# A change to a kernel

A Trainium2 kernel in Tile for eight cores. Each change is traced through the code before it is run; then its result is given, and at the end why.

## The inputs

From the reference program:

~~~python
D_MODEL = 1024
BATCH = 1
SEQ = 512
DEPTH = 1
PLE_DIM = 256
POOL_GROUPS = 4
POOL_GROUP_DIM = 128
POOL_WINDOWS = (2, 4, 8, 16)
POOL_DIM = POOL_GROUPS * POOL_GROUP_DIM
N_HEADS = 8
N_KV_HEADS = 2
HEAD_DIM = 64
Q_GROUP = N_HEADS // N_KV_HEADS
Q_DIM = N_HEADS * HEAD_DIM
KV_DIM = N_KV_HEADS * HEAD_DIM
WINDOW = 128
ATTN_BLOCK = 128
IN_DIM = POOL_DIM + Q_DIM + 2 * KV_DIM
N_EXPERTS = 64
N_EXPERT_GROUPS = 8
TOPK_GROUPS = 4
TOP_K = 8
EXPERT_DIM = 256
SHARED_DIM = 256
ROUTED_SCALE = 2.5
MOE_BLOCK = 256
EPS = 1e-6
kernel_name = "hybrid_pool_swa_moe_block"
_drawn_inputs = setup_float32
def setup_float32(seed: int = 0) -> dict:
    key = jax.random.key(0)
    ks = jax.random.split(key, 32)
    f32 = jnp.float32
    L, D = DEPTH, D_MODEL
    def nrm(k, shape, fan_in):
        return jax.random.normal(k, shape, f32) * (fan_in ** -0.5)
    def gain(k, shape):
        return 1.0 + 0.05 * jax.random.normal(k, shape, f32)
    return {
        "x": jax.random.normal(ks[0], (BATCH, SEQ, D), f32),
        "p": jax.random.normal(ks[1], (DEPTH, BATCH, SEQ, PLE_DIM), f32),
        "g_mix": gain(ks[2], (L, D)),
        "w_in": nrm(ks[3], (L, D, IN_DIM), D),
        "w_pool_mix": nrm(ks[4], (L, POOL_GROUPS, POOL_GROUP_DIM, POOL_GROUP_DIM), POOL_GROUP_DIM),
        "pool_scale": gain(ks[5], (L, POOL_DIM)),
        "w_branch_a": nrm(ks[6], (L, POOL_DIM, D), POOL_DIM),
        "q_gain": gain(ks[7], (L, HEAD_DIM)),
        "k_gain": gain(ks[8], (L, HEAD_DIM)),
        "attn_sinks": 0.5 * jax.random.normal(ks[9], (L, N_HEADS), f32),
        "w_branch_b": nrm(ks[10], (L, Q_DIM, D), Q_DIM),
        "w_gate": nrm(ks[11], (L, D, 2 * D), D),
        "b_gate": 0.1 * jax.random.normal(ks[12], (L, 2 * D), f32),
        "w_out": nrm(ks[13], (L, D, D), D),
        "g_ffn": gain(ks[14], (L, D)),
        "w_router": nrm(ks[15], (L, D, N_EXPERTS), D),
        "router_bias": 0.01 * jax.random.normal(ks[16], (L, N_EXPERTS), f32),
        "w_exp_gate": nrm(ks[17], (L, N_EXPERTS, D, EXPERT_DIM), D),
        "w_exp_up": nrm(ks[18], (L, N_EXPERTS, D, EXPERT_DIM), D),
        "w_exp_down": nrm(ks[19], (L, N_EXPERTS, EXPERT_DIM, D), EXPERT_DIM),
        "w_sh_gate": nrm(ks[20], (L, D, SHARED_DIM), D),
        "w_sh_up": nrm(ks[21], (L, D, SHARED_DIM), D),
        "w_sh_down": nrm(ks[22], (L, SHARED_DIM, D), SHARED_DIM),
        "g_ple": gain(ks[23], (L, D)),
        "w_ple_gate": nrm(ks[24], (L, D, D), D),
        "w_ple_proj": nrm(ks[25], (L, PLE_DIM, D), PLE_DIM),
        "g_ple_post": gain(ks[26], (L, D)),
    }
def setup_float32(seed=0):
    import zlib
    import numpy as np
    out = dict(_drawn_inputs(seed))
    spreads = {}
    factors = {'g_ple': 8.0, 'g_ple_post': 3.059}
    for name, (base, spread) in spreads.items():
        noise = np.random.default_rng([zlib.crc32(name.encode()), seed]).standard_normal(out[name].shape)
        drawn = base * np.exp(spread * noise) if base else spread * noise
        out[name] = __import__('jax').numpy.asarray(drawn.astype(out[name].dtype))
    for name, factor in factors.items():
        out[name] = (out[name] * factor).astype(out[name].dtype)
    return out
def setup_inputs():
    return {k: jnp.asarray(v).astype(jnp.bfloat16) for k, v in setup_float32(0).items()}
~~~

## The kernel

This version passes the check below.

~~~python
from contextlib import ExitStack
import numpy as np
import ml_dtypes
import concourse.bass as bass
from concourse import mybir
from concourse.replica_groups import get_cc_xor_peer_info
ALL = ("core_a", "core_b", "hbm")
BF = mybir.dt.bfloat16
F32 = mybir.dt.float32
HF = mybir.dt.float16
AF = mybir.ActivationFunctionType
OP = mybir.AluOpType
AX = mybir.AxisListType
DEP = mybir.DependencyInfo(mybir.DependencyClass.Sync, mybir.DependencyReason.DATA)
EPS = 1e-6
CAP = 32
GROUPS = [list(range(8))]
def input_shard_spec():
    return {
        "w_gate": (None, None, "hbm"),
        "b_gate": (None, "hbm"),
        "p": (None, None, ALL, None),
        "w_sh_gate": (None, None, ALL),
        "w_sh_up": (None, None, ALL),
        "w_sh_down": (None, ALL, None),
        "w_exp_gate": (None, ALL, None, None),
        "w_exp_up": (None, ALL, None, None),
        "w_exp_down": (None, ALL, None, None),
    }
def _tables():
    bf = ml_dtypes.bfloat16
    bias = np.zeros((8, 128, 4, 256), np.float32)
    core = np.zeros((8, 128, 260), np.float32)
    q = np.arange(64)[:, None]
    j = np.arange(128)
    for r in range(8):
        tk = np.concatenate([np.where(j < 64, 64 * r + j, 64 * (r ^ 1) + j - 64), 128 * (r // 2 - 1) + j])[None, :]
        dist = 64 * r + q - tk
        ok = (dist >= 0) & (dist < 128) & (tk >= 0)
        for m in range(4):
            for hh in range(2):
                slope = 2.0 ** (-(2 * m + hh + 1))
                bias[r, hh * 64:hh * 64 + 64, m] = np.where(ok, -slope * dist, -1e30)
        t = 64 * r + np.arange(64)
        for g, w in enumerate((2, 4, 8, 16)):
            core[r, :, g * 64:g * 64 + 64] = 1.0 / np.minimum(t + 1, w)
        core[r, :, 256] = r >= 2
        core[r, :, 257] = r % 2
        core[r, :, 258] = 1 - r % 2
        core[r, :, 259] = -(r % 2)
    ph = np.zeros((128, 816), np.float16)
    ph[:, 688:816] = np.tile(np.eye(64), (2, 2))
    ph[:, 0:128] = np.eye(128)
    ph[:, 128:256] = np.triu(np.ones((128, 128)), 1)
    for i in range(128):
        for a in range(4):
            ph[i, 256 + a * 64 + (i % 16) * 4 + a] = 1
    ph[:, 512:544] = np.arange(CAP) - 1000.0
    for h in range(8):
        ph[h, 544 + (h % 2) * 64:544 + (h % 2) * 64 + 64] = 1
        ph[h, 672 + h // 2] = 1
    return dict(bias=bias.astype(bf), core=core, ph=ph)
def kernel(tc, ins, outs):
    nc = tc.nc
    T = {k: nc.inline_tensor(np.ascontiguousarray(v), name="tab_" + k) for k, v in _tables().items()}
    I = {k: v for k, v in ins.items()}
    out = outs[0]
    V, S, G, PE = nc.vector, nc.scalar, nc.gpsimd, nc.tensor
    ET = mybir.EngineType
    with ExitStack() as pools:
        sb = pools.enter_context(tc.tile_pool(name="sb", bufs=1))
        psp = pools.enter_context(tc.tile_pool(name="ps", bufs=8, space=bass.MemoryType.PSUM))
        stage = ExitStack()
        p1 = stage.enter_context(tc.tile_pool(name="p1", bufs=1))
        order = pools.enter_context(tc.manual_schedule(engines={ET.PE, ET.DVE, ET.Activation, ET.SP, ET.Pool}))
        def T_(name, shape, dt=BF, pool=None, **k):
            return (pool or sb).tile(list(shape), dt, name=name, **k)
        def bank(shape, dt=F32):
            return psp.tile(list(shape), dt, name="bank", tag="bank")
        def mm(o, l, r, a, b, **k):
            return PE.matmul(o, lhsT=l, rhs=r, start=a, stop=b, **k)
        def held(load, after):
            if after is not None:
                tc.add_manual_dep(load.ins, after.ins.name, DEP, reason="the exchange takes the DMA engines first")
        ld = nc.sync.dma_start
        hs = [slice(0, 512), slice(512, 1024)]
        x = I["x"][0]
        WA = T_("WA", [128, 16384])
        W8 = T_("W8", [128, 8192], tag="WE")
        win = T_("win", [128, 8, 1280], tag="WB")
        wv = I["w_in"][0].rearrange("(k p) n -> p k n", p=128)
        xp = T_("xp", [128, 1024], tag="xp")
        xo = xp[0:64, :]
        xh = WA[:, 10240:11264]
        zero = WA[:, 9728:10240]
        bias = WA[:, 8192:9216].rearrange("p (m k) -> p m k", m=4)
        wpm = WA[:, 9216:9728].rearrange("p (g d) -> p g d", g=4)
        wg = WA[:, 0:8192].rearrange("p (k n) -> p k n", k=8)
        ha = WA[:, 12288:16384].rearrange("p (a f) -> p a f", a=4)
        rows = T_("rows", [30, 128], pool=p1)
        ph = T_("ph", [128, 816], HF)
        ctab = T_("ctab", [128, 260], F32, pool=p1)
        inv, halo = ctab[:, 0:256].rearrange("p (g t) -> p g t", g=4), ctab[:, 256:257]
        odd, even, nodd = ctab[:, 257:258], ctab[:, 258:259], ctab[:, 259:260]
        id16, id64, tri, iot = ph[:, 0:128], ph[0:64, 0:64], ph[:, 128:256], ph[:, 512:544]
        zst = ph[:, 256:512].rearrange("p (a t) -> p a t", a=4)
        gffn = W8[0:64, 3328:4352]
        wr16 = W8[:, 4352:4864].rearrange("p (k n) -> p k n", k=8)
        rb16 = W8[0:64, 4864:4928]
        sinkc = W8[0:8, 4928:4929]
        ld(out=win[:, 0:2, 512:1280], in_=wv[:, 0:2, 512:1280])
        mhalf = T_("mhalf", [128, 16], F32)
        G.memset(mhalf[:], -0.5)
        ones = T_("ones", [128, 1], F32)
        G.memset(ones[:], 1.0)
        G.memset(zero, 0.0)
        pa = nc.scalar.partition_id()
        S.dma_start(out=xo, in_=x[bass.ds(pa * 64, 64), :])
        pid = nc.sync.partition_id()
        ld(out=xp[64:128, :], in_=x[bass.ds(((pid // 2) * 2 + (pid + 1) % 2) * 64, 64), :])
        ld(out=xh, in_=x[bass.ds(((pid // 2 + 3) % 4) * 128, 128), :])
        scr = T_("scr", [128, 1024])
        S.activation(out=scr[:, 0:16], in_=mhalf[:], func=AF.Square)
        ld(out=ph[:], in_=T["ph"][:, :])
        ld(out=ctab[:], in_=T["core"][bass.ds(pid, 1), :, :].rearrange("o p f -> (o p) f"))
        ld(out=win[:, 2:4, 512:1280], in_=wv[:, 2:4, 512:1280])
        ld(out=win[:, 4:8, 512:1280], in_=wv[:, 4:8, 512:1280])
        ld(out=win[:, :, 0:512], in_=wv[:, :, 0:512])
        ld(out=bias, in_=T["bias"][bass.ds(pid, 1), :, :, :].rearrange("o p m k -> (o p) m k"))
        ld(out=wpm, in_=I["w_pool_mix"][0].rearrange("g c d -> c g d"))
        gv = I["w_gate"][0].rearrange("(k p) n -> p k n", p=128)
        for i in range(2):
            ld(out=wg[:, :, hs[i]], in_=gv[:, :, hs[i]])
        wab = T_("wab", [128, 2, 4, 1024], tag="WD")
        wa, wb = wab[:, 0], wab[:, 1]
        ld(out=wa, in_=I["w_branch_a"][0].rearrange("(k p) n -> p k n", p=128))
        ld(out=wb, in_=I["w_branch_b"][0].rearrange("(k p) n -> p k n", p=128))
        G.dma_start(out=rows[0:8, :], in_=I["g_mix"][0].rearrange("(a b) -> a b", b=128))
        G.dma_start(out=rows[8:16, :], in_=I["b_gate"][0].rearrange("(a b) -> a b", b=128))
        G.dma_start(out=rows[16:20, :], in_=I["pool_scale"][0].rearrange("(a b) -> a b", b=128))
        G.dma_start(out=rows[20:21, :].rearrange("o (i d) -> o i d", i=2), in_=I["q_gain"][:, :].unsqueeze(1).to_broadcast([1, 2, 64]))
        G.dma_start(out=rows[21:22, :].rearrange("o (i d) -> o i d", i=2), in_=I["k_gain"][:, :].unsqueeze(1).to_broadcast([1, 2, 64]))
        G.dma_start(out=rows[22:30, :], in_=I["g_ple"][0].rearrange("(a b) -> a b", b=128))
        G.dma_start(out=sinkc, in_=I["attn_sinks"][0].rearrange("(h o) -> h o", o=1))
        G.dma_start(out=rb16, in_=I["router_bias"][:, :].to_broadcast([64, 64]))
        gall = T_("gall", [128, 2, 8, 64], F32, pool=p1)
        gown, gsend = gall[:, 0], gall[:, 1]
        grecv = T_("grecv", [128, 8, 64], F32, pool=p1)
        ex = ExitStack()
        cc = ex.enter_context(tc.collective(replica_groups=GROUPS, shared_outs=[grecv[:]], sems=1, stream="pair"))
        flag = T_("flag", [1, 4], F32)
        wgu, wdn = {}, {}
        def load_expert(e, t, after=None, parts="gud"):
            gu = t[:, 0:4096].rearrange("p (k n) -> p k n", k=8)
            dn = t[:, 4096:6144].rearrange("p (k n) -> p k n", k=2)
            if "g" in parts:
                held(ld(out=gu[:, :, 0:256], in_=I["w_exp_gate"][0, e].rearrange("(k p) n -> p k n", p=128)), after)
            if "u" in parts:
                held(ld(out=gu[:, :, 256:512], in_=I["w_exp_up"][0, e].rearrange("(k p) n -> p k n", p=128)), after)
            if "d" in parts:
                held(ld(out=dn, in_=I["w_exp_down"][0, e].rearrange("(k p) n -> p k n", p=128)), after)
            wgu[e], wdn[e] = gu, dn
        early = [T_(f"we{e}", [128, 6144]) for e in range(3)]
        def pow_(dst, src):
            P, n = src.shape
            G.tensor_tensor(out=dst, in0=src, in1=mhalf[0:P, 0:n], op=OP.pow)
        def rstd(dst, ss, n):
            V.tensor_scalar(out=dst, in0=ss, scalar1=1.0 / n, scalar2=EPS, op0=OP.mult, op1=OP.add)
            pow_(dst, dst)
        def warm(n, w=zero):
            pz = bank([128, 512])
            for _ in range(n):
                mm(pz[:], w[:, 0:128], zero[0:w.shape[0], :], True, True)
        warm(14)
        st = T_("st", [128, 16], F32)
        xsh = T_("xsh", [128, 1024], HF, pool=p1, tag="t2")
        xso = T_("xso", [128, 1024], HF, pool=p1, tag="t5")
        S.activation(out=scr[:], in_=xp[:], func=AF.Square, accum_out=st[:, 0:1])
        V.scalar_tensor_tensor(out=xsh[:], in0=xh, scalar=1.0, in1=xh, op0=OP.mult, op1=OP.mult, accum_out=st[:, 2:3])
        rstd(st[:, 1:2], st[:, 0:1], 1024)
        rstd(st[:, 3:4], st[:, 2:3], 1024)
        gmix = T_("gmix", [128, 8], F32)
        pc = bank([128, 8])
        mm(pc[:], rows[0:8, :], ph[0:8, 0:8], True, True)
        V.tensor_copy(out=gmix[:], in_=pc[:])
        S.mul(out=xso[:], in_=xp[:], mul=st[:, 1:2])
        V.tensor_scalar(out=xsh[:], in0=xh, scalar1=st[:, 3:4], scalar2=halo, op0=OP.mult, op1=OP.mult)
        hT = T_("hT", [128, 8, 256], HF, pool=p1)
        for i, src in ((1, xsh), (0, xso)):
            pt = bank([128, 8, 128], HF)
            for k in range(8):
                PE.transpose(pt[:, k, :], src[:, k * 128:k * 128 + 128], id16)
            V.tensor_tensor(out=hT[:, :, i * 128:i * 128 + 128], in0=pt[:], in1=gmix[:].unsqueeze(2).to_broadcast([128, 8, 128]), op=OP.mult)
        pkvh = bank([128, 256])
        pkvo = bank([128, 256])
        for k2 in range(2):
            for o, lo in ((pkvh, slice(128, 256)), (pkvo, slice(0, 128))):
                for k in range(4 * k2, 4 * k2 + 4):
                    mm(o[:], hT[:, k, lo], win[:, k, 1024:1280], k == 0, k == 7)
        pq = bank([128, 4, 64])
        for m in range(4):
            for k in range(8):
                mm(pq[:, m, :], win[:, k, 512 + m * 128:640 + m * 128], hT[:, k, 0:64], k == 0, k == 7)
        cols = T_("cols", [128, 30], F32)
        pc = bank([128, 30])
        mm(pc[:], rows[:], ph[0:30, 0:30], True, True)
        ssk = T_("ssk", [128, 2, 2], F32, pool=p1)
        sqh = T_("sqh", [128, 2, 2, 64], F32, pool=p1, tag="t3")
        for i, src in ((1, pkvh), (0, pkvo)):
            S.activation(out=sqh[:, i], in_=src[:, 0:128].rearrange("p (h d) -> p h d", d=64), func=AF.Square)
            V.tensor_reduce(out=ssk[:, i, :], in_=sqh[:, i], axis=AX.X, op=OP.add)
        rstd(ssk[:].rearrange("p a b -> p (a b)"), ssk[:].rearrange("p a b -> p (a b)"), 64)
        sqq = T_("sqq", [128, 4, 64], F32, pool=p1, tag="t6")
        S.activation(out=sqq[:], in_=pq[:], func=AF.Square)
        S.copy(out=cols[:], in_=pc[:])
        vo = T_("vo", [128, 128], HF, pool=p1)
        vh = T_("vh", [128, 128], HF, pool=p1)
        S.copy(out=vo[:], in_=pkvo[:, 128:256])
        S.copy(out=vh[:], in_=pkvh[:, 128:256])
        pss = bank([128, 4])
        for m in range(4):
            for hh in range(2):
                mm(pss[hh * 64:hh * 64 + 64, m:m + 1], sqq[hh * 64:hh * 64 + 64, m, :], ones[hh * 64:hh * 64 + 64, :], True, True)
        rq = T_("rq", [128, 4], F32, pool=p1)
        V.tensor_scalar(out=rq[:], in0=pss[:], scalar1=64 * EPS, scalar2=None, op0=OP.add)
        pow_(rq[:], rq[:])
        qkg = T_("qkg", [128, 1], F32)
        V.tensor_tensor(out=qkg[:], in0=cols[:, 20:21], in1=cols[:, 21:22], op=OP.mult)
        kno = T_("kno", [128, 2, 2, 64], HF, pool=p1)
        knh = T_("knh", [128, 2, 2, 64], HF, pool=p1)
        for i, dst, src in ((1, knh, pkvh), (0, kno, pkvo)):
            V.tensor_tensor(out=dst[:], in0=src[:, 0:128].rearrange("p (h d) -> p h d", d=64).unsqueeze(2).to_broadcast([128, 2, 2, 64]),
                            in1=ssk[:, i, :].unsqueeze(2).unsqueeze(3).to_broadcast([128, 2, 2, 64]), op=OP.mult)
        qT = T_("qT", [128, 4, 64], HF, pool=p1)
        V.tensor_scalar(out=qT[:], in0=pq[:], scalar1=qkg[:], scalar2=None, op0=OP.mult)
        hb = T_("hb", [128, 8], F32, pool=p1)
        V.tensor_scalar(out=hb[:], in0=cols[:, 8:16], scalar1=0.5, scalar2=None, op0=OP.mult)
        kT = T_("kT", [128, 2, 256], HF, pool=p1)
        pu = bank([128, 4, 96])
        hT2 = hT[:].rearrange("p k (i t) -> p k i t", i=2)[:, :, :, 112:128]
        def pool_in(gs):
            for g in gs:
                for k in range(8):
                    mm(pu[:, g, 0:64], win[:, k, g * 128:g * 128 + 128], hT[:, k, 0:64], k == 0, k == 7)
                for k in range(8):
                    mm(pu[:, g, 64:96].rearrange("p (i t) -> p i t", i=2), win[:, k, g * 128:g * 128 + 128], hT2[:, k], k == 0, k == 7)
        pool_in(range(2))
        pt = bank([128, 2, 256], HF)
        for kv in range(2):
            for i, src in ((1, knh), (0, kno)):
                PE.transpose(pt[:, kv, i * 128:i * 128 + 128], src[:, kv, :, :].rearrange("p a b -> p (a b)"), id16)
        S.copy(out=kT[:, 0, :], in_=pt[:, 0, :])
        V.tensor_copy(out=kT[:, 1, :], in_=pt[:, 1, :])
        sel32 = T_("sel32", [8, 132], F32, pool=p1)
        sk32 = T_("sk32", [8, 1], F32, pool=p1)
        sel4 = T_("sel4", [8, 4], F32, pool=p1)
        G.tensor_copy(out=sel32[:], in_=ph[0:8, 544:676])
        G.tensor_copy(out=sk32[:], in_=sinkc)
        G.tensor_scalar(out=sel4[:], in0=sel32[:, 128:132], scalar1=sk32[:], scalar2=None, op0=OP.mult)
        idb = T_("idb", [128, 128])
        G.tensor_copy(out=idb[:], in_=id16)
        id32 = T_("id32", [64, 64], F32)
        G.tensor_copy(out=id32[:], in_=id64)
        pair = T_("pair", [128, 128], F32)
        G.tensor_copy(out=pair[:], in_=ph[:, 688:816])
        sc = T_("sc", [128, 4, 256], F32, pool=p1, tag="t4")
        mx = T_("mx", [128, 4], F32, pool=p1)
        nmx = T_("nmx", [128, 4], F32, pool=p1)
        den = T_("den", [128, 4], F32, pool=p1)
        es = T_("es", [128, 4], F32, pool=p1)
        pr = T_("pr", [128, 4, 256], HF, pool=p1, tag="t1")
        prb = T_("prb", [128, 4, 256], HF, pool=p1)
        pS = [bank([128, 2, 256]) for _ in range(2)]
        for m in range(4):
            for hh in range(2):
                mm(pS[m // 2][hh * 64:hh * 64 + 64, m % 2, :], qT[hh * 64:hh * 64 + 64, m, :], kT[hh * 64:hh * 64 + 64, m // 2, :], True, True)
        psk = bank([128, 4])
        mm(psk[:], sel32[:, 0:128], sel4[:], True, True)
        nsink = T_("nsink", [128, 4], F32, pool=p1)
        V.tensor_scalar(out=nsink[:], in0=psk[:], scalar1=-1.0, scalar2=None, op0=OP.mult)
        pool_in(range(2, 4))
        u = T_("u", [128, 4, 80], F32, pool=p1)
        ut = T_("ut", [128, 4, 32], F32, pool=p1)
        S.copy(out=u[:, :, 16:80], in_=pu[:, :, 0:64])
        S.copy(out=ut[:], in_=pu[:, :, 64:96])
        for half in range(2):
            h2 = slice(2 * half, 2 * half + 2)
            for m in (2 * half, 2 * half + 1):
                V.scalar_tensor_tensor(out=sc[:, m, :], in0=pS[half][:, m % 2, :], scalar=rq[:, m:m + 1], in1=bias[:, m, :], op0=OP.mult, op1=OP.add)
            V.tensor_reduce(out=mx[:, h2], in_=sc[:, h2, :], axis=AX.X, op=OP.max)
            V.scalar_tensor_tensor(out=nmx[:, h2], in0=mx[:, h2], scalar=-1.0, in1=nsink[:, h2], op0=OP.mult, op1=OP.min)
            for m in (2 * half, 2 * half + 1):
                S.activation(out=pr[:, m, :], in_=sc[:, m, :], func=AF.Exp, bias=nmx[:, m:m + 1], accum_out=den[:, m:m + 1])
        V.tensor_tensor(out=es[:], in0=nmx[:], in1=nsink[:], op=OP.subtract)
        S.activation(out=es[:], in_=es[:], func=AF.Exp)
        G.tensor_scalar(out=ut[:, :, 16:32], in0=ut[:, :, 16:32], scalar1=even, scalar2=None, op0=OP.mult)
        G.tensor_scalar(out=ut[:, :, 0:16], in0=ut[:, :, 0:16], scalar1=odd, scalar2=None, op0=OP.mult)
        G.tensor_tensor(out=u[:, :, 0:16], in0=ut[:, :, 0:16], in1=ut[:, :, 16:32], op=OP.add)
        sD = [T_(f"s{i}", [128, 4, 80], F32, pool=p1) for i in range(4)]
        prev = u
        for lv in range(4):
            d = 1 << lv
            lo = (2 << lv) - 1
            G.tensor_tensor(out=sD[lv][:, lv:, lo:80], in0=prev[:, lv:, lo:80], in1=prev[:, lv:, lo - d:80 - d], op=OP.add)
            prev = sD[lv]
        pm = T_("pm", [128, 4, 64], F32, pool=p1)
        for g in range(4):
            G.tensor_tensor(out=pm[:, g, :], in0=sD[g][:, g, 16:80], in1=inv[:, g, :], op=OP.mult)
        pmb = T_("pmb", [128, 4, 64], HF, pool=p1)
        G.tensor_tensor(out=pmb[:], in0=pm[:], in1=u[:, :, 16:80], op=OP.subtract)
        for h in range(2):
            pg = bank([128, 4, 128])
            for m in range(4):
                for k in range(8):
                    mm(pg[:, m, :], wg[:, k, (h * 4 + m) * 128:(h * 4 + m) * 128 + 128], hT[:, k, 0:128], k == 0, k == 7)
            for m in range(4):
                S.activation(out=gall[:, :, h * 4 + m, :], in_=pg[:, m, :].rearrange("p (i t) -> p i t", i=2), func=AF.Tanh,
                             scale=0.5, bias=hb[:, h * 4 + m:h * 4 + m + 1])
        for arm in tc.SwitchCoreId([ET.Pool], n=128):
            peer = get_cc_xor_peer_info(arm.logical, 1, node_id_4=arm.node_id_4)
            cc.remote_dma(grecv[:], gsend, remote_sem=cc.sems[0], pid=peer.peer_pid, routing_id=peer.peer_routing_id, dma_engine_mask=peer.peer_dma_mask)
        sent = G.memset(flag[:, 0:1], 0.0)
        cc.wait_inc(cc.sems[0], 16, acquire=[grecv[:]])
        ex.close()
        wrT = T_("wrT", [8, 8, 64], HF)
        swT = T_("swT", [64, 64], HF)
        ex = ExitStack()
        cc = ex.enter_context(tc.collective(replica_groups=GROUPS, shared_outs=[ha, wrT[:]], sems=2))
        opened = G.memset(flag[:, 1:2], 0.0)
        ld(out=gffn, in_=I["g_ffn"][:, :].to_broadcast([64, 1024]))
        wo = T_("wo", [128, 8, 1024], tag="WC")
        ov = I["w_out"][0].rearrange("(k p) n -> p k n", p=128)
        ld(out=wo[:, :, 0:256], in_=ov[:, :, 0:256])
        held(ld(out=wo[:, :, 256:512], in_=ov[:, :, 256:512]), sent)
        ld(out=wo[:, :, 512:768], in_=ov[:, :, 512:768])
        ld(out=wo[:, :, 768:1024], in_=ov[:, :, 768:1024])
        ld(out=wr16, in_=I["w_router"][0].rearrange("(k p) n -> p k n", p=128))
        load_expert(0, early[0][:], opened)
        W7 = T_("W7", [128, 10240], tag="WB")
        wsgu = W7[:, 0:512].rearrange("p (k n) -> p k n", k=8)
        wsd = W7[:, 512:1536]
        ld(out=wsgu[:, :, 0:32], in_=I["w_sh_gate"][0].rearrange("(k p) n -> p k n", p=128))
        ld(out=wsgu[:, :, 32:64], in_=I["w_sh_up"][0].rearrange("(k p) n -> p k n", p=128))
        for a in range(4):
            ld(out=wsd[a * 32:a * 32 + 32, :], in_=I["w_sh_down"][0])
        V.tensor_tensor(out=den[:], in0=den[:], in1=es[:], op=OP.add)
        V.reciprocal(out=den[:], in_=den[:])
        for m in range(4):
            V.tensor_scalar(out=prb[:, m, :], in0=pr[:, m, :], scalar1=den[:, m:m + 1], scalar2=None, op0=OP.mult)
        warm(4, hT[:, 0, :])
        pTh = T_("pTh", [128, 4, 128], HF, pool=p1)
        pTo = T_("pTo", [128, 4, 128], HF, pool=p1)
        pt = bank([128, 4, 128], HF)
        pt2 = bank([128, 4, 128], HF)
        for m in range(4):
            PE.transpose(pt[:, m, :], prb[:, m, 128:256], id16)
            PE.transpose(pt2[:, m, :], prb[:, m, 0:128], id16)
        V.tensor_copy(out=pTh[:], in_=pt[:])
        S.copy(out=pTo[:], in_=pt2[:])
        pX = bank([128, 4, 64])
        for g in range(4):
            mm(pX[:, g, :], wpm[:, g, :], pmb[:, g, :], True, True)
        xT = T_("xT", [128, 4, 64], HF, pool=p1)
        V.tensor_tensor(out=xT[:], in0=pX[:], in1=cols[:, 16:20].unsqueeze(2).to_broadcast([128, 4, 64]), op=OP.mult)
        pA = bank([128, 4, 64])
        for m in range(4):
            for hh in range(2):
                kv = m // 2
                o = pA[hh * 64:hh * 64 + 64, m, :]
                mm(o, vh[:, kv * 64:kv * 64 + 64], pTh[:, m, hh * 64:hh * 64 + 64], True, False)
                mm(o, vo[:, kv * 64:kv * 64 + 64], pTo[:, m, hh * 64:hh * 64 + 64], False, True)
        aT = T_("aT", [128, 4, 64], HF, pool=p1)
        V.tensor_copy(out=aT[:], in_=pA[:])
        py = []
        for w, a in ((wa, xT), (wb, aT)):
            p = bank([128, 8, 64])
            for m in range(8):
                for k in range(4):
                    mm(p[:, m, :], w[:, k, m * 128:m * 128 + 128], a[:, k, :], k == 0, k == 3)
            py.append(p)
        warm(8, aT[:].rearrange("p a b -> p (a b)"))
        gt = T_("gt", [128, 16, 64], F32, pool=p1)
        gd = T_("gd", [128, 8, 64], F32, pool=p1, tag="t3")
        mg = T_("mg", [128, 2, 512], F32, pool=p1, tag="t4")
        V.tensor_tensor(out=gd[:], in0=grecv[:], in1=gown, op=OP.subtract)
        V.scalar_tensor_tensor(out=gt[:, 0:8, :], in0=gd[:], scalar=odd, in1=gown, op0=OP.mult, op1=OP.add)
        V.scalar_tensor_tensor(out=gt[:, 8:16, :], in0=gd[:], scalar=nodd, in1=grecv[:], op0=OP.mult, op1=OP.add)
        for h in range(2):
            V.scalar_tensor_tensor(out=mg[:, h, :].rearrange("p (a b) -> p a b", b=64), in0=gt[:, h * 8:h * 8 + 8, :], scalar=1.0, in1=py[h][:], op0=OP.add, op1=OP.mult)
        mT = T_("mT", [128, 8, 64], HF, pool=p1, tag="t5")
        V.tensor_tensor(out=mT[:].rearrange("p a b -> p (a b)"), in0=mg[:, 0, :], in1=mg[:, 1, :], op=OP.add)
        wr = T_("wr", [128, 8, 64], F32, pool=p1, tag="t2")
        G.tensor_copy(out=wr[:], in_=wr16)
        rb = T_("rb", [64, 64], F32, pool=p1)
        G.tensor_copy(out=rb[:], in_=rb16)
        x1 = T_("x1", [64, 1024], F32)
        xg1 = T_("xg1", [64, 1024], F32, tag="h2")
        xgT = T_("xgT", [128, 8, 64], F32, pool=p1, tag="t1")
        send = T_("send", [64, 1024], tag="send")
        cs = [slice(0, 512), slice(512, 768), slice(768, 1024)]
        po = []
        for c in cs:
            p = bank([64, c.stop - c.start])
            for k in range(8):
                mm(p[:], mT[:, k, :], wo[:, k, c], k == 0, k == 7)
            po.append(p)
        p32 = [bank([128, 4, 64]) for _ in range(2)]
        for i, c in enumerate(cs):
            V.scalar_tensor_tensor(out=x1[:, c], in0=po[i][:], scalar=0.5, in1=xp[0:64, c], op0=OP.mult, op1=OP.add)
            S.activation(out=scr[0:64, c], in_=x1[:, c], func=AF.Square, accum_out=st[0:64, 4 + i:5 + i])
            V.tensor_tensor(out=xg1[:, c], in0=x1[:, c], in1=gffn[:, c], op=OP.mult)
            for k in range(c.start // 128, c.stop // 128):
                PE.transpose(p32[k // 4][:, k % 4, :], xg1[:, k * 128:k * 128 + 128], id32[:])
            if i == 0:
                V.tensor_scalar(out=st[0:64, 4:5], in0=st[0:64, 4:5], scalar1=1024 * EPS, scalar2=None, op0=OP.add)
            if i == 1:
                V.tensor_tensor(out=st[0:64, 4:5], in0=st[0:64, 4:5], in1=st[0:64, 5:6], op=OP.add)
        V.tensor_scalar(out=st[0:64, 6:7], in0=st[0:64, 6:7], scalar1=st[0:64, 4:5], scalar2=1.0 / 1024, op0=OP.add, op1=OP.mult)
        pow_(st[0:64, 6:7], st[0:64, 6:7])
        V.tensor_copy(out=xgT[:, 0:4, :], in_=p32[0][:])
        plg = bank([64, 64])
        S.mul(out=send[:, hs[0]], in_=xg1[:, hs[0]], mul=st[0:64, 6:7])
        V.tensor_scalar(out=send[:, hs[1]], in0=xg1[:, hs[1]], scalar1=st[0:64, 6:7], scalar2=None, op0=OP.mult)
        V.tensor_copy(out=xgT[:, 4:8, :], in_=p32[1][:])
        V.tensor_scalar(out=st[0:64, 7:8], in0=st[0:64, 6:7], scalar1=-1.0, scalar2=None, op0=OP.mult)
        for k in range(8):
            mm(plg[:], xgT[:, k, :], wr[:, k, :], k == 0, k == 7)
        if True:
            inc0 = cc.remote_dma_broadcast_einops(ha, send[:], remote_sem=cc.sems[0], repeat="R (p a) f -> S (R p) a f", sizes=dict(a=4))
            trig = G.memset(flag[:, 2:3], 0.0)
            load_expert(1, early[1][:], trig, "gu")
            s_ = T_("s_", [64, 64], F32, pool=p1)
            S.activation(out=s_[:], in_=plg[:], func=AF.Exp, scale=st[0:64, 7:8])
            V.tensor_scalar(out=s_[:], in0=s_[:], scalar1=1.0, scalar2=None, op0=OP.add)
            V.reciprocal(out=s_[:], in_=s_[:])
            ch = T_("ch", [64, 64], F32, pool=p1)
            V.tensor_tensor(out=ch[:], in0=s_[:], in1=rb[:], op=OP.add)
            g8 = T_("g8", [64, 8, 8], F32, pool=p1)
            for g in range(8):
                V.max(out=g8[:, g, :], in_=ch[:, g * 8:g * 8 + 8])
            gs = T_("gs", [64, 8], F32)
            V.tensor_tensor(out=gs[:], in0=g8[:, :, 0], in1=g8[:, :, 1], op=OP.add)
            t4 = T_("t4_", [64, 8], F32)
            V.max(out=t4[:], in_=gs[:])
            V.memset(t4[:, 4:8], -2e38)
            rk = T_("rk", [64, 8], F32)
            V.match_replace(out=rk[:], in_to_replace=t4[:], in_values=gs[:], imm_value=1e38)
            V.tensor_scalar(out=rk[:], in0=rk[:], scalar1=5e37, scalar2=-1e30, op0=OP.is_lt, op1=OP.mult)
            mc = T_("mc", [64, 8, 8], F32, pool=p1)
            V.tensor_tensor(out=mc[:], in0=ch[:].rearrange("p (a b) -> p a b", b=8), in1=rk[:].unsqueeze(2).to_broadcast([64, 8, 8]), op=OP.add)
            mcf = mc[:].rearrange("p a b -> p (a b)")
            t8 = T_("t8", [64, 8], F32)
            V.max(out=t8[:], in_=mcf)
            mr = T_("mr", [64, 64], F32, pool=p1)
            V.match_replace(out=mr[:], in_to_replace=t8[:], in_values=mcf, imm_value=-3e38)
            V.scalar_tensor_tensor(out=mr[:], in0=mr[:], scalar=-2e38, in1=s_[:], op0=OP.is_lt, op1=OP.mult, accum_out=st[0:64, 8:9])
            V.tensor_scalar(out=st[0:64, 8:9], in0=st[0:64, 8:9], scalar1=1e-20, scalar2=None, op0=OP.add)
            V.reciprocal(out=st[0:64, 9:10], in_=st[0:64, 8:9])
            sw = T_("sw", [64, 64], HF)
            V.tensor_scalar(out=sw[:], in0=mr[:], scalar1=st[0:64, 9:10], scalar2=2.5, op0=OP.mult, op1=OP.mult)
            warm(12, send[:])
            pw = bank([64, 64], HF)
            PE.transpose(pw[:], sw[:], id64)
            V.tensor_copy(out=swT[:], in_=pw[:])
            inc1 = cc.remote_dma_broadcast_einops(wrT[:], swT[:], remote_sem=cc.sems[1], rearrange="R (S e) t -> S e R t", sizes=dict(e=8))
            trig = G.memset(flag[:, 3:4], 0.0)
            cc.wait_inc(cc.sems[0], inc0, acquire=[ha])
            cc.wait_inc(cc.sems[1], inc1, acquire=[wrT[:]])
            ex.close()
        stage.close()
        p2 = pools.enter_context(tc.tile_pool(name="p2", bufs=1, reuse_waits="tile"))
        W6 = T_("W6", [128, 8192], tag="WD")
        gpost, prow = W6[:, 6144:6656], W6[0:64, 6656:6912]
        WC = T_("WCx", [128, 8192], tag="WC")
        load_expert(1, early[1][:], trig, "d")
        load_expert(2, early[2][:], trig)
        load_expert(3, W7[:, 4096:10240], trig)
        load_expert(4, WA[:, 0:6144], trig)
        load_expert(5, WA[:, 6144:12288], trig)
        load_expert(6, W6[:, 0:6144], trig)
        load_expert(7, WC[:, 0:6144], trig)
        wpp = WC[:, 6144:8192].rearrange("p (k n) -> p k n", k=2)
        ld(out=prow, in_=I["p"][0, 0, :, :])
        for h in range(2):
            ld(out=gpost[h * 64:h * 64 + 64, :], in_=I["g_ple_post"][:, hs[h]].to_broadcast([64, 512]))
        ld(out=wpp, in_=I["w_ple_proj"][0].rearrange("(k p) n -> p k n", p=128))
        wpg = T_("wpg", [128, 8, 1024], tag="WE")
        gw = I["w_ple_gate"][0].rearrange("(k p) n -> p k n", p=128)
        for h in range(2):
            ld(out=wpg[:, :, hs[h]], in_=gw[:, :, hs[h]])
        h2T = T_("h2T", [128, 4, 8, 128], pool=p2, tag="od")
        pSh = []
        def shared_in(a):
            pt = bank([128, 8, 128], BF)
            for k in range(8):
                PE.transpose(pt[:, k, :], ha[:, a, k * 128:k * 128 + 128], idb[:])
            if a % 2:
                S.copy(out=h2T[:, a], in_=pt[:])
            else:
                V.tensor_copy(out=h2T[:, a], in_=pt[:])
        def shared_mid():
            for i in range(2):
                p = bank([128, 128])
                for a in range(4):
                    for k in range(8):
                        mm(p[a * 32:a * 32 + 32, :], wsgu[:, k, i * 32:i * 32 + 32], h2T[:, a, k, :], k == 0, k == 7, tile_position=(0, a * 32))
                pSh.append(p)
            ths = T_("ths", [128, 128], F32, pool=p2)
            S.activation(out=ths[:], in_=pSh[0][:], func=AF.Tanh, scale=0.5)
            V.scalar_tensor_tensor(out=ths[:], in0=ths[:], scalar=1.0, in1=pSh[0][:], op0=OP.add, op1=OP.mult)
            V.scalar_tensor_tensor(out=ats[:], in0=ths[:], scalar=0.5, in1=pSh[1][:], op0=OP.mult, op1=OP.mult)
        ats = T_("ats", [128, 128], HF, pool=p2)
        shared_in(0)
        shared_in(1)
        pw = bank([128, 4, 8])
        wv4 = wrT[:].rearrange("e r (p a) -> e (r p) a", a=4)
        for a in range(4):
            mm(pw[:, a, :], wv4[:, :, a], ph[0:8, 0:8], True, True)
        mk = T_("mk", [128, 32], HF, pool=p2)
        V.tensor_scalar(out=mk[:], in0=pw[:].rearrange("p a e -> p (a e)"), scalar1=0.0, scalar2=None, op0=OP.is_gt)
        ppos = bank([128, 32])
        mm(ppos[:], tri, mk[:], True, True)
        wc = T_("wc", [128, 4, 8], F32, pool=p2)
        S.copy(out=wc[:], in_=pw[:])
        pos = T_("pos", [128, 4, 8], F32, pool=p2)
        V.scalar_tensor_tensor(out=pos[:].rearrange("p a e -> p (a e)"), in0=mk[:], scalar=-1000.0, in1=ppos[:], op0=OP.mult, op1=OP.add)
        oh = T_("oh", [128, 4, 8, CAP], pool=p2)
        ow = T_("ow", [128, 8, 4, CAP], HF, pool=p2)
        def onehot(e0, n):
            V.tensor_tensor(out=oh[:, :, e0:e0 + n, :], in0=iot.unsqueeze(1).unsqueeze(1).to_broadcast([128, 4, n, CAP]),
                            in1=pos[:, :, e0:e0 + n].unsqueeze(3).to_broadcast([128, 4, n, CAP]), op=OP.is_equal)
        y = T_("y", [128, 8, 1024], pool=p2)
        xg = y[:].rearrange("p e (k s) -> p k e s", k=8)
        def gather(e0, n):
            per = 4 // n
            for kk in range(0, 8, per):
                pg = bank([128, per, 4, n * CAP])
                for i in range(per):
                    for a in range(4):
                        k = kk + i
                        mm(pg[:, i, a, :], ha[:, a, k * 128:k * 128 + 128], oh[:, a, e0:e0 + n, :].rearrange("p e c -> p (e c)"), True, True)
                for i in range(per):
                    dst = xg[:, kk + i, e0:e0 + n, :].rearrange("p e (a c) -> p e a c", a=4)
                    src = pg[:, i].rearrange("p a (e c) -> p e a c", c=CAP)
                    if (kk + i) % 2 == 0:
                        S.copy(out=dst, in_=src)
                    else:
                        V.tensor_copy(out=dst, in_=src)
        def gate_up(e):
            pH = bank([128, 4, 128])
            for m in range(4):
                for k in range(8):
                    mm(pH[:, m, :], wgu[e][:, k, m * 128:m * 128 + 128], xg[:, k, e, :], k == 0, k == 7)
            return pH
        def swish(pH):
            th = p2.tile([128, 2, 128], F32, name="th", tag="th", bufs=2)
            S.activation(out=th[:], in_=pH[:, 0:2, :], func=AF.Tanh, scale=0.5)
            V.scalar_tensor_tensor(out=th[:], in0=th[:], scalar=1.0, in1=pH[:, 0:2, :], op0=OP.add, op1=OP.mult)
            at = p2.tile([128, 2, 128], BF, name="at", tag="at", bufs=2)
            V.scalar_tensor_tensor(out=at[:], in0=th[:], scalar=0.5, in1=pH[:, 2:4, :], op0=OP.mult, op1=OP.mult)
            return at
        def down(e, at):
            for h in range(2):
                pY = bank([128, 512])
                for f in range(2):
                    mm(pY[:], at[:, f, :], wdn[e][:, f, hs[h]], f == 0, f == 1)
                if h == 0:
                    S.copy(out=y[:, e, 0:512], in_=pY[:])
                else:
                    V.tensor_copy(out=y[:, e, 512:1024], in_=pY[:])
        x1b = T_("x1b", [64, 2, 1024], pool=p2)
        onehot(0, 2)
        shared_in(2)
        gather(0, 2)
        shared_in(3)
        onehot(2, 2)
        pH = gate_up(0)
        gather(2, 2)
        onehot(4, 4)
        for a in range(4):
            G.tensor_tensor(out=ow[:, :, a, :], in0=oh[:, a, :, :], in1=wc[:, a, :].unsqueeze(2).to_broadcast([128, 8, CAP]), op=OP.mult)
        at = swish(pH)
        pH = gate_up(1)
        down(0, at)
        at = swish(pH)
        gather(4, 4)
        shared_mid()
        sT = T_("sT", [128, 8, 128], HF, pool=p2)
        for e in range(2, 8):
            pH = gate_up(e)
            down(e - 1, at)
            at = swish(pH)
            if e == 3:
                pt = bank([128, 8, 128], HF)
                for i in range(8):
                    PE.transpose(pt[:, i, :], ow[:, i, :, :].rearrange("p a c -> p (a c)"), id16)
                S.copy(out=sT[:], in_=pt[:])
            if e == 6:
                S.copy(out=x1b[:, 0, :], in_=x1[:])
                V.tensor_tensor(out=x1b[:, 1, :], in0=x1[:], in1=x1b[:, 0, :], op=OP.subtract)
        sp = T_("sp", [128, 8], F32)
        pp = T_("pp", [128, 512], F32, pool=p2, tag="x1b2")
        od = T_("od", [128, 2, 4, 512], pool=p2)
        rv = T_("rv", [128, 2, 4, 512], pool=p2, tag="rv")
        with tc.collective(replica_groups=GROUPS, shared_outs=[rv[:]], sems=2) as cc:
            incs = []
            def scatter(pO, h, es):
                for e in es:
                    for a in range(4):
                        r = slice(a * 32, a * 32 + 32)
                        l, m = (sT[r, e - 1, :], y[r, e - 1, hs[h]]) if e else (ats[r, :], wsd[r, hs[h]])
                        mm(pO[a][:], l, m, e == 0, e == 8, tile_position=(a * 32, 0))
            for h in range(2):
                pO = [bank([128, 512]) for _ in range(4)]
                scatter(pO, h, range(8))
                if h == 0:
                    down(7, at)
                scatter(pO, h, range(8, 9))
                for a in range(4):
                    if a % 2:
                        S.copy(out=od[:, h, a, :], in_=pO[a][:])
                    else:
                        V.tensor_copy(out=od[:, h, a, :], in_=pO[a][:])
                incs.append(cc.remote_dma_broadcast_einops(rv[:, h], od[:, h], remote_sem=cc.sems[h], rearrange="R (S p) a n -> S (R p) a n", sizes=dict(p=16)))
            for h in range(2):
                cc.wait_inc(cc.sems[h], incs[h], acquire=[rv[:, h]])
        hp = [slice(0, 64), slice(64, 128)]
        p2x = bank([128, 512])
        for i in range(2):
            for h in range(2):
                mm(p2x[hp[h], :], id64, x1b[:, i, hs[h]], i == 0, False, tile_position=(0, h * 64))
        pT = T_("pT", [128, 2, 64], HF)
        pm_ = bank([128, 512])
        for k in range(2):
            mm(pm_[:, k * 64:k * 64 + 64], prow[:, k * 128:k * 128 + 128], id64, True, True)
        S.copy(out=pT[:].rearrange("p k t -> p (k t)"), in_=pm_[:, 0:128])
        pP = bank([128, 512])
        for k in range(2):
            for h in range(2):
                mm(pP[hp[h], :], pT[:, k, :], wpp[:, k, hs[h]], k == 0, k == 1, tile_position=(0, h * 64))
        S.activation(out=scr[:, 0:512], in_=pP[:], func=AF.Square, accum_out=sp[:, 0:1])
        warm(3)
        mm(pm_[:, 128:129], pair[:], sp[:, 0:1], True, True)
        V.tensor_scalar(out=sp[:, 1:2], in0=pm_[:, 128:129], scalar1=4.0 / 1024, scalar2=4 * EPS, op0=OP.mult, op1=OP.add)
        pow_(sp[:, 1:2], sp[:, 1:2])
        V.tensor_tensor(out=pp[:], in0=pP[:], in1=gpost, op=OP.mult)
        oa = early[0][:, 0:4096].rearrange("p (r c f) -> p r c f", r=8, c=2)
        x2b = T_("x2b", [128, 512], tag="send")
        xrT = T_("xrT", [128, 4, 2, 64])
        tg = T_("tg", [128, 512], F32, tag="h2")
        cs = [slice(0, 256), slice(256, 512)]
        with tc.collective(replica_groups=GROUPS, shared_outs=[oa], sems=2, stream="out") as cc:
            for h in range(2):
                for a in range(4):
                    mm(p2x[hp[h], :], zst[:, a, :], rv[:, h, a, :], False, a == 3, tile_position=(0, h * 64))
            warm(2)
            S.copy(out=x2b[:], in_=p2x[:])
            S.activation(out=scr[:, 0:512], in_=p2x[:], func=AF.Square, accum_out=sp[:, 2:3])
            pXT = bank([128, 4, 2, 64])
            for j in range(4):
                mm(pXT[:, j].rearrange("p h t -> p (h t)"), x2b[:, j * 128:j * 128 + 128], id16, True, True)
            warm(2)
            gple = cols[:, 22:30].rearrange("p (h j) -> p j h", h=2)
            V.tensor_tensor(out=xrT[:], in0=pXT[:], in1=gple.unsqueeze(3).to_broadcast([128, 4, 2, 64]), op=OP.mult)
            mm(pm_[:, 129:130], pair[:], sp[:, 2:3], True, True)
            V.tensor_scalar(out=sp[:, 4:5], in0=pm_[:, 129:130], scalar1=4.0 / 1024, scalar2=4 * EPS, op0=OP.mult, op1=OP.add)
            pow_(sp[:, 4:5], sp[:, 4:5])
            for c in range(2):
                pG = bank([128, 256])
                for j in range(4):
                    for i in range(2):
                        k = i * 4 + j
                        for h in range(2):
                            mm(pG[hp[h], :], xrT[:, j, i, :], wpg[:, k, h * 512 + c * 256:h * 512 + c * 256 + 256], j + i == 0, j + i == 4 and j == 3, tile_position=(0, h * 64))
                S.activation(out=tg[:, cs[c]], in_=pG[:], func=AF.Tanh, scale=sp[:, 4:5])
                V.scalar_tensor_tensor(out=tg[:, cs[c]], in0=tg[:, cs[c]], scalar=1.0, in1=pp[:, cs[c]], op0=OP.add, op1=OP.mult)
                V.scalar_tensor_tensor(out=oa[:, 0, c, :], in0=tg[:, cs[c]], scalar=sp[:, 1:2], in1=p2x[:, cs[c]], op0=OP.mult, op1=OP.add)
                for arm in tc.SwitchCoreId([ET.Pool], n=128):
                    r = arm.logical % 8
                    if r:
                        to = get_cc_xor_peer_info(arm.logical, r, node_id_4=arm.node_id_4)
                        cc.remote_dma(oa[:, r, c, :], oa[:, 0, c, :], remote_sem=cc.sems[c],
                                      pid=to.peer_pid, routing_id=to.peer_routing_id, dma_engine_mask=to.peer_dma_mask)
                    else:
                        n = sum(bin(get_cc_xor_peer_info(arm.logical + i, i, node_id_4=arm.node_id_4).peer_dma_mask).count("1") for i in range(1, 8))
                        cc.wait_entry_barrier(synchronizes=[oa[:, :, c, :]])
                        cc.wait_inc(cc.sems[c], n, acquire=[oa[:, :, c, :]])
                for h in range(2):
                    (S if h and c else nc.sync).dma_start(out=out[0].rearrange("(r t) f -> t r f", t=64)[:, :, h * 512 + c * 256:h * 512 + c * 256 + 256], in_=oa[hp[h], :, c, :])
        stage.close()
~~~

## The check

Each version is built for the chip and then run in the instruction-level simulator with its race detector on. The run must end, and the outputs must be finite and agree with the reference within bounds. A version can fail by a data race, a semaphore race, a deadlock, NaN or inf, wrong values, a read of memory that it has not written, or a refusal by the build. The simulator fills memory that was never written with NaN and refuses most reads of bytes that still belong to an earlier tile. Tile gives a tile its slot at its first write; tiles of one tag take their slots in the order in which the code first writes them, while other ready work may be reordered; a deadlock over slots is found when the kernel is built. The race detector takes semaphore waits and drains, with what follows from them, as order. Queue order serves between TensorE's matmuls and transposes, except in the row-tile case below; on another engine it does not order a compute instruction's write after an earlier compute instruction's read, whatever the distance. It also counts as data races, when nothing orders them, two engines on one PSUM bank and 32-partition quadrant, reads included; two matmuls from different row tiles of one tiling mode into one bank and quadrant; and two Pool instructions in which different Q7 cores both read or both write the same 16 partitions, the cores being counted from each operand's start partition. A wait on an engine's compute instruction covers its earlier compute instructions. Most reads of SBUF or PSUM bytes last written under another tensor's name are refused, padding included.

## Change 1, to the kernel above

~~~diff
--- before.py
+++ after.py
@@ -48,7 +48,8 @@
         core[r, :, 257] = r % 2
         core[r, :, 258] = 1 - r % 2
         core[r, :, 259] = -(r % 2)
-    ph = np.zeros((128, 816), np.float16)
+    ph = np.zeros((128, 817), np.float16)
+    ph[:, 816] = 1
     ph[:, 688:816] = np.tile(np.eye(64), (2, 2))
     ph[:, 0:128] = np.eye(128)
     ph[:, 128:256] = np.triu(np.ones((128, 128)), 1)
@@ -98,7 +99,7 @@
         wg = WA[:, 0:8192].rearrange("p (k n) -> p k n", k=8)
         ha = WA[:, 12288:16384].rearrange("p (a f) -> p a f", a=4)
         rows = T_("rows", [30, 128], pool=p1)
-        ph = T_("ph", [128, 816], HF)
+        ph = T_("ph", [128, 817], HF)
         ctab = T_("ctab", [128, 260], F32, pool=p1)
         inv, halo = ctab[:, 0:256].rearrange("p (g t) -> p g t", g=4), ctab[:, 256:257]
         odd, even, nodd = ctab[:, 257:258], ctab[:, 258:259], ctab[:, 259:260]
@@ -509,6 +510,27 @@
             S.activation(out=ths[:], in_=pSh[0][:], func=AF.Tanh, scale=0.5)
             V.scalar_tensor_tensor(out=ths[:], in0=ths[:], scalar=1.0, in1=pSh[0][:], op0=OP.add, op1=OP.mult)
             V.scalar_tensor_tensor(out=ats[:], in0=ths[:], scalar=0.5, in1=pSh[1][:], op0=OP.mult, op1=OP.mult)
+        yo = early[0][:, 0:4096].rearrange("p (h a n) -> p h a n", h=2, a=4)
+        thx = T_("thx", [128, 2, 128], F32, pool=p2)
+        atx = T_("atx", [128, 2, 128], pool=p2)
+        wov = T_("wov", [128, 4, 8], F32, pool=p2)
+        def dense(pH, pY):
+            V.scalar_tensor_tensor(out=wov[:], in0=pos[:], scalar=CAP - 1000.5, in1=wc[:], op0=OP.is_gt, op1=OP.mult)
+            V.memset(yo, 0.0)
+            kept = dict(wgu), dict(wdn)
+            for e in range(8):
+                load_expert(e, early[1][:])
+                for a in range(4):
+                    for m in range(4):
+                        for k in range(8):
+                            mm(pH[:, m, :], wgu[e][:, k, m * 128:m * 128 + 128], h2T[:, a, k, :], k == 0, k == 7)
+                    swish(pH, (thx, atx))
+                    for h in range(2):
+                        for f in range(2):
+                            mm(pY[:], atx[:, f, :], wdn[e][:, f, hs[h]], f == 0, f == 1)
+                        V.scalar_tensor_tensor(out=yo[:, h, a, :], in0=pY[:], scalar=wov[:, a, e:e + 1], in1=yo[:, h, a, :], op0=OP.mult, op1=OP.add)
+            wgu.update(kept[0])
+            wdn.update(kept[1])
         ats = T_("ats", [128, 128], HF, pool=p2)
         shared_in(0)
         shared_in(1)
@@ -524,6 +546,8 @@
         S.copy(out=wc[:], in_=pw[:])
         pos = T_("pos", [128, 4, 8], F32, pool=p2)
         V.scalar_tensor_tensor(out=pos[:].rearrange("p a e -> p (a e)"), in0=mk[:], scalar=-1000.0, in1=ppos[:], op0=OP.mult, op1=OP.add)
+        pcnt = bank([1, 32])
+        mm(pcnt[:], ph[:, 816:817], mk[:], True, True)
         oh = T_("oh", [128, 4, 8, CAP], pool=p2)
         ow = T_("ow", [128, 8, 4, CAP], HF, pool=p2)
         def onehot(e0, n):
@@ -552,11 +576,11 @@
                 for k in range(8):
                     mm(pH[:, m, :], wgu[e][:, k, m * 128:m * 128 + 128], xg[:, k, e, :], k == 0, k == 7)
             return pH
-        def swish(pH):
-            th = p2.tile([128, 2, 128], F32, name="th", tag="th", bufs=2)
+        def swish(pH, pool=None):
+            th = p2.tile([128, 2, 128], F32, name="th", tag="th", bufs=2) if pool is None else pool[0]
             S.activation(out=th[:], in_=pH[:, 0:2, :], func=AF.Tanh, scale=0.5)
             V.scalar_tensor_tensor(out=th[:], in0=th[:], scalar=1.0, in1=pH[:, 0:2, :], op0=OP.add, op1=OP.mult)
-            at = p2.tile([128, 2, 128], BF, name="at", tag="at", bufs=2)
+            at = p2.tile([128, 2, 128], BF, name="at", tag="at", bufs=2) if pool is None else pool[1]
             V.scalar_tensor_tensor(out=at[:], in0=th[:], scalar=0.5, in1=pH[:, 2:4, :], op0=OP.mult, op1=OP.mult)
             return at
         def down(e, at):
@@ -571,6 +595,10 @@
         x1b = T_("x1b", [64, 2, 1024], pool=p2)
         onehot(0, 2)
         shared_in(2)
+        cnt = T_("cnt", [1, 1], F32, pool=p2)
+        V.tensor_reduce(out=cnt[:], in_=pcnt[:], axis=AX.X, op=OP.max)
+        over = T_("over", [1, 1], mybir.dt.int32, pool=p2)
+        V.tensor_scalar(out=over[:], in0=cnt[:], scalar1=-float(CAP), scalar2=0.0, op0=OP.add, op1=OP.max)
         gather(0, 2)
         shared_in(3)
         onehot(2, 2)
@@ -595,6 +623,11 @@
                 for i in range(8):
                     PE.transpose(pt[:, i, :], ow[:, i, :, :].rearrange("p a c -> p (a c)"), id16)
                 S.copy(out=sT[:], in_=pt[:])
+            if e == 5:
+                full = nc.values_load(over[:], engines=[ET.PE, ET.DVE, ET.Activation, ET.SP, ET.Pool], min_val=0, max_val=128 - CAP)
+                dH, dY = bank([128, 4, 128]), bank([128, 512])
+                with tc.If(full > 0, preferred_fallthrough_block=False):
+                    dense(dH, dY)
             if e == 6:
                 S.copy(out=x1b[:, 0, :], in_=x1[:])
                 V.tensor_tensor(out=x1b[:, 1, :], in0=x1[:], in1=x1b[:, 0, :], op=OP.subtract)
@@ -621,6 +654,8 @@
                         S.copy(out=od[:, h, a, :], in_=pO[a][:])
                     else:
                         V.tensor_copy(out=od[:, h, a, :], in_=pO[a][:])
+                with tc.If(full > 0, preferred_fallthrough_block=False):
+                    V.tensor_tensor(out=od[:, h], in0=od[:, h], in1=yo[:, h], op=OP.add)
                 incs.append(cc.remote_dma_broadcast_einops(rv[:, h], od[:, h], remote_sem=cc.sems[h], rearrange="R (S p) a n -> S (R p) a n", sizes=dict(p=16)))
             for h in range(2):
                 cc.wait_inc(cc.sems[h], incs[h], acquire=[rv[:, h]])
~~~

### Trace

1. The hunks, in order.
 - `_tables`: `ph` goes from 816 to 817 columns; column 816 is all ones.
 - The SBUF tile `ph` becomes `[128, 817]` fp16.
 - New view `yo` over `early[0][:, 0:4096]`; new p2 tiles `thx`, `atx`, `wov`; new function `dense`, which reloads `early[1]`.
 - New bank `pcnt` `[1, 32]`, with one matmul.
 - `swish` takes an optional pair of tiles.
 - New `cnt` and `over` (int32), two Vector instructions.
 - At `e == 5`: `values_load` on five engines, banks `dH` and `dY`, and an `If` around `dense`.
 - In the final scatter: an `If` around `od += yo`, ahead of each broadcast.

2. Table width. `ld(out=ph[:], in_=T["ph"][:, :])` has 817 columns on both sides. Old slices end at 816 and keep their offsets. Column 816 starts at byte 1632, a multiple of the 2-byte element. The one load fills all 817 columns before any matmul reads them. Closed.

3. Space. Tiles in `sb`, in bytes per partition with 32-byte padding: WA 32768, WE 16384, WB 20480, xp 2048, ph 1664 (was 1632), WD 16384, WC 16384, three experts 36864, scr 2048, x1 4096, h2 4096, send 2048. These sum to 155264. The small ones (mhalf 64, ones 32, flag 32, st 64, gmix 32, cols 128, qkg 32, idb 256, id32 256, pair 512, wrT 1024, swT 128, four of 32, sw 128, sp 32, pT 256, xrT 1024) sum to 4128. Total 159392.
 p2: od/h2T 8192, ths 512, ats 256, mk 64, wc 128, pos 128, oh 2048, ow 2048, y 16384, th 2048, at 1024, x1b 4096, sT 2048, x1b2 2048, rv 8192, in all 49216. New: thx 1024, atx 512, wov 128, cnt 32, over 32, in all 1728. p2 becomes 50944.
 159392 + 50944 = 210336. The Trainium skill's SBUF page gives 224 KiB active less 16 KiB scratch, about 208 KiB = 212992. About 2656 bytes remain. p1, about 48000, is smaller than p2 and is closed before p2 opens. The sum fits, tightly.

4. Count matmul. `mm(pcnt[:], ph[:, 816:817], mk[:], True, True)`: stationary `[128, 1]`, moving `[128, 32]`, both fp16, output `[1, 32]` fp32 in its own bank. `mk` was written by Vector and already feeds `ppos`. The output is the number of selected tokens per (a, e). Vector reads it after `shared_in(2)`. Can its bank block others? `pcnt` is read by an instruction that needs only `pcnt`; of the next banks, the one for `shared_in(2)` comes before the read in Vector's order and those of `gather(0, 2)` after it. No cycle.

5. The overflow value. `cnt` is the maximum over 32 columns. `over = max(cnt - 32, 0)`; its int32 output takes an exact integer. A count is at most 128, so `over` is at most 96 = `128 - CAP`. Both inputs are written before they are read: `cnt` by the reduce, `over` by the next Vector instruction. The reduce has one PSUM input, and neither instruction has two SBUF inputs.

6. Does `dense` select the tokens that the one-hot drops? `pos = -1000*mk + ppos`, and `tri` is strictly upper, so a selected token gets rank - 1000. `iot` is c - 1000 for c = 0..31, so rank 32 and above has no slot. `pos > CAP - 1000.5 = -968.5`: rank 31 gives -969, false; rank 32 gives -968, true. An unselected token has pos >= 0, true, but `wc` is 0 there. `wov` is therefore the weight of dropped tokens only. Shapes match: pos and wc are both `[128, 4, 8]`.

7. Row mapping. `yo[p, h, a]` comes from `h2T[:, a, k, :]`, whose columns are the partitions of `ha[:, a]`. `pO[a]` has rows given by the columns of `sT`, which are the partitions of `ow[:, e, a, :]`. Same (p, a). The scale agrees as well: `swish` multiplies by 0.5 in both paths, and the weight is `wc` in both.

8. Is `early[0]` free when `yo` is zeroed? Expert 0 is read by `gate_up(0)` and `down(0, at)`, both before the `e` loop. `yo` covers 0:4096; no later expert uses it. After the loop `oa` views the same tile; `yo` is last read in the `h == 1` block, before the collective "out" is opened. The new read waits on local work only, so the ready signal for `oa` gains no wait on a peer. Same tensor name throughout, so the bytes do not change owner.

9. Is `early[1]` free? `down(1)` runs at `e == 2`, as `down(e - 1, at)`. The block comes at `e == 5`, after `gate_up(5)` and `down(4)`. Inside, trip e = 0 loads expert 0 into `early[1]`, e = 7 the last; each load follows the previous trip's PE reads by Tile's WAR tracking. `wgu` and `wdn` are replaced during tracing for all eight and then restored from `kept`, so `gate_up(6)` and `gate_up(7)` still read W6 and WC. Without that restoration they would read the wrong weights; the two `update` lines close it.

10. Is `h2T` alive? It has tag "od" in p2, shared with `od`, bufs 1. `dense` reads it at `e == 5`; `od` is first written in the scatter, later. All four parts were filled by `shared_in(0..3)`. Closed.

11. PSUM in `dense`. `dH` has four accumulation groups one after another in one bank, each finished before the next begins; nothing is left open when bits are cleared. `dY` is rewritten after Vector has read it, through Tile's dependency. `dH` is read by Scalar, then by Vector through `thx`, so not both at once. Slots: 8 banks, and at this point all but the pH of expert 5 are being drained by earlier reads; `dH` and `dY` wait only on instructions written before them.

12. Operands in `dense`. `wov[:, a, e:e + 1]` is an fp32 scalar; `in0` is PSUM and `in1` SBUF, one PSUM input. `yo` is read and written in place at the same addresses. `atx` and `wdn` are bf16 on both sides. Nothing touches PSUM from Pool.

13. Control flow. All five engines load `full`, and Tile treats an `If` as a unit. If the block is skipped, is something read unwritten? `yo` is read only under the same `full > 0`, so zeroing and reading go together. Every other reader uses tiles written outside. When skipped, `od` goes out as before. Does Pool hold up a peer? Pool waits for `over`, which depends on the first exchange, already awaited by `wait_inc`. Cores may take different branches; remote sends lie outside both blocks, so increment counts stay equal.
 SP had already issued every expert and PLE load above, so its wait on `over` delays no weight that `over` needs.

14. How the builder balances semaphores across a skipped block containing DMAs is not in the printed lines; Tile owns those semaphores.

15. Weighing. No fault was found. The riskiest access is the overwriting of `early[0]` and `early[1]`, closed by `down(e - 1, at)` having consumed expert 1 at `e == 2` and by `wgu.update(kept[0])`. What remains is the narrow SBUF margin and the conditional blocks' handling by the builder. The forecast is that the version passes, with a refusal by the build as the main alternative.

Verdict before the run: it passes the check (chance of passing: 75 in 100).

### Result

The version passed the check.

## Why change 1 passed

A near version deadlocked:

~~~text
concourse.bass_interp.DeadlockException: Deadlock detected!
Tile at_1580 (needed by I-1537, BassTileConditionalBlock from kernel.py::628) is waiting for a slot of tag 'at' (without tag= or offset=, a tile's tag is its name) of pool 'p2' (bufs=2); only 1 of that tag's slots is held (by at_1521), but this control-flow block can't start until as many are free as its body uses.
If the tiles on a line above must be live at the same time, raise bufs= for their tag or give some of them another tag.
Core 0, ins I-3038, InstMatmult from kernel.py::82 deadlocked waiting for instruction I-3034, InstMatmult from kernel.py::82 to start in instruction I-3038
[cut]
~~~

From that version to this one:

~~~diff
--- before.py
+++ after.py
@@ -512,6 +512,8 @@
             V.scalar_tensor_tensor(out=ats[:], in0=ths[:], scalar=0.5, in1=pSh[1][:], op0=OP.mult, op1=OP.mult)
         yo = early[0][:, 0:4096].rearrange("p (h a n) -> p h a n", h=2, a=4)
-        def dense():
-            wov = T_("wov", [128, 4, 8], F32, pool=p2)
+        thx = T_("thx", [128, 2, 128], F32, pool=p2)
+        atx = T_("atx", [128, 2, 128], pool=p2)
+        wov = T_("wov", [128, 4, 8], F32, pool=p2)
+        def dense(pH, pY):
             V.scalar_tensor_tensor(out=wov[:], in0=pos[:], scalar=CAP - 1000.5, in1=wc[:], op0=OP.is_gt, op1=OP.mult)
             V.memset(yo, 0.0)
@@ -520,13 +522,11 @@
                 load_expert(e, early[1][:])
                 for a in range(4):
-                    pH = bank([128, 4, 128])
                     for m in range(4):
                         for k in range(8):
                             mm(pH[:, m, :], wgu[e][:, k, m * 128:m * 128 + 128], h2T[:, a, k, :], k == 0, k == 7)
-                    at = swish(pH)
+                    swish(pH, (thx, atx))
                     for h in range(2):
-                        pY = bank([128, 512])
                         for f in range(2):
-                            mm(pY[:], at[:, f, :], wdn[e][:, f, hs[h]], f == 0, f == 1)
+                            mm(pY[:], atx[:, f, :], wdn[e][:, f, hs[h]], f == 0, f == 1)
                         V.scalar_tensor_tensor(out=yo[:, h, a, :], in0=pY[:], scalar=wov[:, a, e:e + 1], in1=yo[:, h, a, :], op0=OP.mult, op1=OP.add)
             wgu.update(kept[0])
@@ -577,9 +577,9 @@
                     mm(pH[:, m, :], wgu[e][:, k, m * 128:m * 128 + 128], xg[:, k, e, :], k == 0, k == 7)
             return pH
-        def swish(pH):
-            th = p2.tile([128, 2, 128], F32, name="th", tag="th", bufs=2)
+        def swish(pH, pool=None):
+            th = p2.tile([128, 2, 128], F32, name="th", tag="th", bufs=2) if pool is None else pool[0]
             S.activation(out=th[:], in_=pH[:, 0:2, :], func=AF.Tanh, scale=0.5)
             V.scalar_tensor_tensor(out=th[:], in0=th[:], scalar=1.0, in1=pH[:, 0:2, :], op0=OP.add, op1=OP.mult)
-            at = p2.tile([128, 2, 128], BF, name="at", tag="at", bufs=2)
+            at = p2.tile([128, 2, 128], BF, name="at", tag="at", bufs=2) if pool is None else pool[1]
             V.scalar_tensor_tensor(out=at[:], in0=th[:], scalar=0.5, in1=pH[:, 2:4, :], op0=OP.mult, op1=OP.mult)
             return at
@@ -626,6 +626,7 @@
             if e == 5:
                 full = nc.values_load(over[:], engines=[ET.PE, ET.DVE, ET.Activation, ET.SP, ET.Pool], min_val=0, max_val=128 - CAP)
+                dH, dY = bank([128, 4, 128]), bank([128, 512])
                 with tc.If(full > 0, preferred_fallthrough_block=False):
-                    dense()
+                    dense(dH, dY)
             if e == 6:
                 S.copy(out=x1b[:, 0, :], in_=x1[:])
~~~

The place most easily broken is slot use inside `with tc.If(full > 0, ...)` at `e == 5`. The last `at = swish(pH)` before the block is expert 5's, and its result stays live until `down(e - 1, at)` at `e == 6`, after the block. Tag `at` has `bufs=2`.

In the near version `dense` called `at = swish(pH)` for 8 experts times 4 values of `a`, 32 tiles of that tag. The message states the deciding rule: the block "can't start until as many are free as its body uses". One slot was held, by `at_1521`. That is expert 5's tile, since expert 4's had its last reader in `down(e - 1, at)` just before and no other `at` tile is live across the block. The body needed both. The release lies behind the block and the block waits for the release, so the build found a deadlock and no program reached a chip.

The passing version takes no slot of tag `at` or `th` in the body. `thx` and `atx` are single tiles whose tags are their own names, which no other tile holds, and `swish(pH, (thx, atx))` uses them. The calls that make `dH`, `dY` and `wov` stand outside the body too, but a slot is given at the first write, which is inside it; `dH` and `dY` are two tiles of tag `bank`, which has 8 slots, in place of new ones on every turn. Whether `bank` or `th` alone would have stopped the near version was not run; the message names only `at`.

`early[1]` is free because `down(1)` came at `e == 2`, and `kept` restores the weight views. No printed line shows that any count exceeded 32, so a run of `dense` itself is not shown.

The trace in hindsight. The forecast was right, but no step closed the real risk. Step 12 lists `atx` only for its dtype, and no step noticed that expert 5's `at` is live across the block.

Step 11 is false in "all but the pH of expert 5 are being drained": `at = swish(pH)` precedes `if e == 5`, so that bank has its readers too.

Step 13 is false in "the first exchange, already awaited by `wait_inc`". `over` rests on `wrT`, in the second collective opened, and `wait_inc` holds no engine; the matmuls that read `wrT` wait.

The space total recounts to 210336, with about 2,500 left. The pass settles the space doubt and that the build accepts the blocks. Step 14 rested on what the printed lines do not show.

To carry over. When a Tile conditional block allocates tiles from a tag shared with code around it, count the slots its body uses against those held by tiles live across the block; tiles with a tag of their own, which nothing live across the block holds, avoid that clash.
